# A change to a kernel

A Trainium2 kernel in raw Bass. Each change is traced through the code before it is run; then its result is given, and at the end why.

## The inputs

From the reference program:

~~~python
D_MODEL = 1024
BATCH = 1
SEQ = 256
DEPTH = 2
DEC_BATCH = 8
DEC_SEQ = 8
PAST_LEN = 1024
PAGE_SIZE = 128
N_A_LAYERS = DEPTH // 2
N_B_LAYERS = DEPTH - N_A_LAYERS
POOL_WINDOWS = (2, 4, 8, 16)
N_POOL_GROUPS = len(POOL_WINDOWS)
POOL_GROUP_DIM = D_MODEL // N_POOL_GROUPS
POOL_STATE = max(POOL_WINDOWS) - 1
N_HEADS = 16
HEAD_DIM = D_MODEL // N_HEADS
N_KV_HEADS = 4
HEADS_PER_KV = N_HEADS // N_KV_HEADS
CMP_BLOCK = 32
CMP_STRIDE = 16
CMP_HIDDEN = 2 * HEAD_DIM
SEL_BLOCK = 64
N_SEL = 16
WINDOW = 512
Q_BLOCK = 128
SEL_Q_BLOCK = 64
N_PAGED_SLOTS = 4
ROPE_THETA = 10000.0
SCALE = HEAD_DIM ** -0.5
N_GROUPS = 4
EXPERTS_PER_GROUP = 4
N_EXPERTS = N_GROUPS * EXPERTS_PER_GROUP
D_EXPERT = 512
TOP_K_INNER = 2
EPS = 1e-6
NEG = -1e30
TINY = 1e-30
BIG = 1e4
kernel_name = 'yoco_pool_nsa_hmoe_step'
~~~

The reference program's inputs, by name, type and shape:

~~~text
x_prompt: float32 [1, 256, 1024]
x_sample: float32 [8, 8, 1024]
state_pool: float32 [1, 8, 15, 1024]
cache_kv: float32 [80, 128, 4, 4, 64]
page_table: int32 [8, 8]
state_win: float32 [8, 512, 2, 4, 64]
norm_mix: float32 [2, 1024]
norm_ffn: float32 [2, 1024]
pool_w: float32 [1, 4, 256, 256]
pool_scale: float32 [1, 1024]
kv_norm: float32 [1024]
w_kv: float32 [1024, 1536]
k_norm: float32 [3, 64]
cmp_pe: float32 [2, 32, 64]
cmp_w1: float32 [2, 2048, 128]
cmp_b1: float32 [2, 128]
cmp_w2: float32 [2, 128, 64]
w_qg: float32 [1, 1024, 1072]
q_norm: float32 [1, 64]
w_o: float32 [1, 1024, 1024]
router_group: float32 [2, 1024, 4]
router_expert: float32 [2, 1024, 16]
w_gate_up: float32 [2, 16, 1024, 1024]
w_down: float32 [2, 16, 512, 1024]
~~~

## The kernel

This version passes the check below. Parts that the changes do not touch are left out, as marked.

~~~python
import math
from contextlib import ExitStack, contextmanager
import concourse.bass as bass
from concourse import mybir
F32 = mybir.dt.float32
F32R = mybir.dt.float32r
I32 = mybir.dt.int32
ALU = mybir.AluOpType
ACT = mybir.ActivationFunctionType
AX = mybir.AxisListType
P = 128
D = 1024
KD = D // P
SEQ, NSEQ, STEPS = 256, 8, 8
NEWTOK = NSEQ * STEPS
TOK = SEQ + NEWTOK
TILE_ROWS = (P, P, NEWTOK)
NT = len(TILE_ROWS)
# ... lines 19 to 33 left out
NE, NG, EPG, FE = 16, 4, 4, 512
CAP = 64
SCALE = HD ** -0.5
EPS = 1e-6
# ... lines 38 to 51 left out
class Map:
# ... lines 53 to 98 left out
    OTP = 38480
class Steps:
    def __init__(self, eng, sem, base=0):
        self.eng, self.sem, self.n, self.base = eng, sem, 0, base
    def add(self, ins):
        ins.then_inc(self.sem, 1)
        self.n += 1
        self.eng.wait_ge(self.sem, self.base + self.n)
# ... lines 107 to 110 left out
        M = {}
        M["H"] = sb("residual", [P, NT, D])
        M["C"] = sb("constants", [P, NCONST["C"]])
        M["gT"] = sb("gainsT", [P, 5, KD])
        M["stat"] = sb("row_stats", [P, 64])
# ... lines 116 to 121 left out
        M["ps"] = [ctx.enter_context(nc.psum_tensor(f"bank{i}", [P, 512], F32)) for i in range(8)]
        M["spill"] = nc.dram_tensor("ffn_input", [TOK, D], F32, kind="Internal").ap()
# ... lines 124 to 148 left out
def router_place(M):
    return piece(M, RING * 2 * D + KD * TOK, P, KD, 32)
def piece(M, at, *dims):
    v = M["arena"][0:dims[0], at:at + math.prod(dims[1:])]
    names = "abc"[:len(dims) - 1]
    return v.rearrange(f"p ({' '.join(names)}) -> p {' '.join(names)}", **dict(zip(names, dims[1:])))
def new_sem(nc, M, name):
    M["sems"].append(nc.alloc_semaphore(name))
    return M["sems"][-1]
# ... lines 158 to 160 left out
def const(M, name, rows=P):
    table, at, w = CONST[name]
    return M[table][0:rows, at:at + w]
def keep_streaming(nc, M, bank, n):
    for _ in range(n):
        nc.tensor.matmul(M["ps"][bank][:, 0:2 * P], const(M, "ident"), M["C"][:, 0:2 * P], start=True, stop=True)
def row_sums(act, scratch, stat, src, summed, rooted, scaled):
    for i, rows in enumerate(TILE_ROWS):
# ... lines 169 to 174 left out
PROMPT_TILES = (1, 0)
def pool_operands(M):
    A, at = M["A"], 6 * D
# ... lines 178 to 184 left out
    def __init__(self, nc, M):
        words = M["ring"][:, :, :, :].rearrange("p r a n -> p (r a n)")
        at = lambda unit, n: words[:, place_of(0, unit) * 2 * D:place_of(0, unit) * 2 * D + n]
        self.W1 = at(self.FREE + 4, 4096).rearrange("p (k h i n) -> p k h i n", k=2, h=2, i=8)
        self.RAW = [at(u, 4096).rearrange("p (g k n) -> p g k n", g=NPAGE, k=2) for u in (self.FREE + 2, self.FREE)]
        self.last = at(self.FREE, 512).rearrange("p (k n) -> p k n", k=2)
        self.pages_in = new_sem(nc, M, "page_ids_landed")
        self.w_in = [[new_sem(nc, M, f"ahead_weights_landed{k}{h}") for h in range(2)] for k in range(2)]
        self.raw_in = [new_sem(nc, M, f"ahead_pages_landed{s}") for s in range(len(HIDDEN_FIRST))]
        self.half_in = [[new_sem(nc, M, f"ahead_pages_landed0{k}_{odd}") for odd in range(2)] for k in range(2)]
        self.hidden, self.copied = new_sem(nc, M, "ahead_hidden_ready"), new_sem(nc, M, "ahead_hidden_copied")
        self.stored = [new_sem(nc, M, f"ahead_hidden_stored{s}") for s in range(len(HIDDEN_FIRST))]
# ... lines 197 to 232 left out
    def copy(self, nc, act, M, m, stage):
        act.wait_ge(self.hidden, m + 1)
        nc.scalar.copy(stage, M["ps"][6 + m % 2][:, 1:257]).then_inc(self.copied, 1)
# ... lines 236 to 238 left out
def pool_mixer(nc, I, O, M):
    A, H, XT, ps, ahead = M["A"], M["H"], M["XT"], M["ps"], M["ahead"]
    gain, pscale, SP, PM, PW = pool_operands(M)
    XN = A[:, 2 * D:5 * D].rearrange("p (i n) -> p i n", i=NT)
    at = 6 * D + NPOOL * NPM + NPOOL * 2 * GD
    scratch, prod = XN[:, 0, :], A[:, at:at + D]
    stat = M["stat"]
    S = STATE * NSEQ
    with ExitStack() as ctx:
        sem = lambda n: new_sem(nc, M, n)
        x_in = [sem(f"x_landed{i}") for i in range(NT)]
        gain_in, scale_in, mats_in, weights_in, consts_in = (sem("pool_gain_landed"), sem("pool_scale_landed"),
                                                             sem("pool_mats_landed"), sem("pool_weights_landed"),
                                                             sem("constants_landed"))
        cleared, summed, scaled, rooted = sem("stats_cleared"), sem("pool_summed"), sem("pool_scaled"), sem("pool_rooted")
        chain, xn_ready = sem("pool_chain"), sem("pool_xn_ready")
        mixed, mix_copied = sem("pool_mixed"), sem("pool_mix_copied")
        projected, added, stored = sem("pool_projected"), sem("pool_added"), sem("pool_stored")
# ... lines 257 to 378 left out
RING = 17
SHIFT = (6, 0)
PRELOADED = (1, 3, 4, 5, 8, 9, 10, 11, 12, 15)
EARLY = (0, 2, 6, 7, 13, 14, 16)
BATCH = 8
# ... lines 384 to 396 left out
    last = UNITS * PAIRS - 1
    return last - (place_of(layer, last) - place) % RING
def load_unit(sp, I, M, layer, n):
    pair, j = divmod(n, UNITS)
    if j < KD:
        src = I["gate_up_units"][layer, 2 * pair + j // 4, j % 4]
    else:
        src = I["down_units"][layer, 2 * pair + j % 2, (j - KD) // 2]
    sp.dma_start(M["ring"][:, place_of(layer, n)].rearrange("p a n -> p (a n)"), src).then_inc(M["unit_in"][n % RING], 16)
def ffn(nc, I, O, M, layer):
    with ExitStack() as ctx:
        def sb(name, shape, dtype=F32):
            return ctx.enter_context(nc.sbuf_tensor(f"ffn{layer}_{name}", shape, dtype))
        R = {
            "comb": sb("weights", [P, NT, NE]), "comb_over": sb("weights_over", [P, NT, NE]),
            "parts": sb("weight_parts_and_ident", [P, NT, TURNED], F32R), "member": sb("member", [P, NT, NE]),
            "rank": sb("rank", [P, NT, NE]), "list": sb("over_list", [1, 3 * NE]),
            "over": sb("over_ids", [1, MAXOVER + 1], I32),
            "xp": sb("x_parts", [P, 2, NT, D], F32R),
# ... lines 416 to 423 stand in the diff
        self.square, self.LT = space[:, 0:D], R["route"][:, 0:TOK]
        self.STAGE = space[:, D:D + 512].rearrange("p (k n) -> p k n", k=2)
        at, rows = RING * 2 * D, NT * (1 + NG)
        self.XT, self.WR = piece(M, at, P, KD, TOK), router_place(M)
        at += KD * TOK + KD * 32
        self.scratch = piece(M, at, P, D)
        self.above, self.equal = piece(M, at, P, rows, EPG, 2 * EPG), piece(M, at + rows * EPG * 2 * EPG, P, rows, EPG, EPG)
        self.T = router_tables(R)
        self.summed, self.scaled, self.rooted, self.chain = sem("summed"), sem("scaled"), sem("rooted"), sem("chain")
        self.high, self.low, self.turned = sem("high_ready"), sem("low_ready"), sem("turned")
        self.spilled = sem("rows_spilled")
        self.by_dve, self.by_act = sem("copied_by_dve"), sem("copied_by_act")
        self.columns, self.lt_ready = sem("logit_columns_ready"), sem("logit_columns_copied")
        self.logits, self.member_in, self.ranks = sem("logits_ready"), sem("members_ready"), sem("ranks_ready")
        self.w_scaled, self.scale_in = sem("router_weights_scaled"), sem("row_scales_ready")
        self.scored, self.compared = sem("logits_scaled"), sem("logits_compared")
    def sync(self, sp, I):
        M, ahead, layer = self.M, self.M["ahead"], self.layer
        def spill():
# ... lines 443 to 457 left out
    def scalar(self, act):
        nc, M, H, ps, stat, XP, XT = self.nc, self.M, self.M["H"], self.M["ps"], self.M["stat"], self.R["xp"], self.XT
# ... lines 460 to 465 left out
        def copy_high(i):
            r = slice(0, TILE_ROWS[i])
            act.activation(XP[r, 0, i, :], H[r, i, :], ACT.Copy, scale=stat[r, 12 + i:13 + i]).then_inc(self.high, 1)
        def copy_turned(i):
            rows = TILE_ROWS[i]
            act.wait_ge(self.turned, 2 * i + 2)
            nc.scalar.copy(XT[:, 4:8, i * P:i * P + rows],
                           ps[2 * i + 1][:, 0:4 * rows].rearrange("p (k t) -> p k t", k=4)).then_inc(self.by_act, 1)
# ... lines 474 to 490 left out
    def gpsimd(self):
        nc, M = self.nc, self.M
        clear_past(nc, M)
        nc.gpsimd.tensor_tensor(self.WR, self.WR, M["gT"][:, (1, 4)[self.layer], :].unsqueeze(2).broadcast_to([P, KD, 32]),
                                ALU.mult).then_inc(self.w_scaled, 1)
    def tensor(self, pe):
        nc, M, H, ps, layer = self.nc, self.M, self.M["H"], self.M["ps"], self.layer
        ident, ahead, member = const(M, "ident"), M["ahead"], self.R["member"]
        def turn(i):
            rows = TILE_ROWS[i]
            for half in range(2):
                for k in range(4):
                    c = 4 * half + k
                    last = pe.transpose(ps[2 * i + half][:, k * rows:(k + 1) * rows],
                                        H[0:rows, i, c * P:(c + 1) * P], ident[0:rows, 0:rows])
                last.then_inc(self.turned, 1)
        def score():
            pe.wait_ge(self.by_dve, NT)
            pe.wait_ge(self.by_act, NT)
            pe.wait_ge(self.w_scaled, 1)
            for k in range(KD):
                last = pe.matmul(ps[0][32 * (k % 4):32 * (k % 4) + 32, 0:TOK], self.WR[:, k, :], self.XT[:, k, :],
                                 start=(k < 4), stop=(k >= 4))
            last.then_inc(self.columns, 1)
        def rows_of_logits():
            pe.wait_ge(self.lt_ready, 1)
            for i, rows in enumerate(TILE_ROWS):
                last = pe.matmul(ps[1][0:rows, 32 * i:32 * i + NG + NE], self.LT[:, i * P:i * P + rows], const(M, "gather32"),
                                 start=True, stop=True)
            last.then_inc(self.logits, 1)
# ... lines 521 to 535 left out
        flat = member[:, :, :].rearrange("p i e -> p (i e)")
# ... lines 537 to 545 left out
    def vector(self, dve):
        nc, M, H, ps, stat, T, XT = self.nc, self.M, self.M["H"], self.M["ps"], self.M["stat"], self.T, self.XT
        st = Steps(dve, self.chain)
        V = nc.vector
        for i, rows in enumerate(TILE_ROWS):
# ... lines 551 to 565 left out
        V.tensor_tensor(T["L"][:, 0:2], cols[:, 0:2], wide(0, 2, slice(0, P)), ALU.mult).then_inc(self.scored, 1)
        few = slice(0, NEWTOK)
        V.tensor_tensor(T["L"][few, 2:3], cols[few, 2:3], wide(2, 3, few), ALU.mult).then_inc(self.scored, 1)
        dve.wait_ge(self.scored, 2)
        R3 = NT * (1 + NG)
        rows_of = T["L"].rearrange("p i (g e) -> p (i g) e", e=EPG)
        other = rows_of.unsqueeze(2).broadcast_to([P, R3, EPG, EPG])
        own = rows_of.unsqueeze(3).broadcast_to([P, R3, EPG, EPG])
        tie = const(M, "tie").rearrange("p (a b) -> p a b", a=EPG).unsqueeze(1).broadcast_to([P, R3, EPG, EPG])
# ... lines 575 to 579 left out
        place, top2 = T["place"], T["top2"]
        st.add(V.tensor_reduce(place.rearrange("p i (g e) -> p (i g) e", e=EPG), self.above, AX.X, ALU.add))
        V.tensor_scalar(top2, place, 2.0, None, ALU.is_lt).then_inc(self.compared, 1)
        V.tensor_scalar(T["ghot"], place[:, :, 0:NG], 0.0, None, ALU.is_equal).then_inc(self.compared, 1)
        dve.wait_ge(self.compared, 5)
        member, rank = self.R["member"], self.R["rank"]
        st.add(V.tensor_tensor(member[:, :, :].rearrange("p i (g e) -> p i g e", g=NG),
                               T["ghot"].unsqueeze(3).broadcast_to([P, NT, NG, EPG]),
                               top2[:, :, NG:].rearrange("p i (g e) -> p i g e", g=NG), ALU.mult))
        V.memset(member[NEWTOK:P, NT - 1, :], 0.0).then_inc(self.member_in, 1)
        self.low_part(dve, 0)
        dve.wait_ge(self.member_in, 1)
        dve.wait_ge(self.ranks, 1)
# ... lines 593 to 601 stand in the diff
def router_tables(R):
    at, T = [0], {}
    def take(name, *dims):
        n = NT
        for d in dims:
# ... lines 607 to 617 left out
    at[0] = max(at[0], TOK)
# ... lines 619 to 621 left out
def router_weights(nc, dve, M, R, exp_in, exp_out, ready, listed, chain):
    V, T = nc.vector, router_tables(R)
    st = Steps(dve, chain)
    comb, over, rank = R["comb"], R["comb_over"], R["rank"]
    parts = R["parts"][:, :, 0:2 * NE].rearrange("p i (e x) -> p i e x", x=2)
# ... lines 627 to 653 left out
    st.add(V.tensor_scalar(flag, R["total"][0:1, :], float(CAP), None, ALU.is_gt))
# ... lines 655 to 674 left out
def moe(nc, I, O, M, R, layer, space, front):
    H, ps, XP, RW = M["H"], M["ps"], R["xp"], M["ring"]
    ident, slots = const(M, "ident"), const(M, "slots")
# ... lines 678 to 680 left out
    with ExitStack() as ctx:
        def sb(name, shape, dtype=F32):
            return ctx.enter_context(nc.sbuf_tensor(f"moe{layer}_{name}", shape, dtype))
        SG = sb("gather", [P, NT, BATCH * CAP], F32R)
# ... lines 685 to 690 left out
        sem = lambda n: new_sem(nc, M, f"moe{layer}_{n}")
        sg, gathered, xs = sem("gather_ready"), sem("rows_gathered"), sem("gatheredT_ready")
# ... lines 693 to 695 left out
        total_in, gT, gi = sem("totals_copied"), M["gT"], (1, 4)[layer]
        down_half = sem("down_first_half")
        yh, yl, scattered, added = sem("down_high"), sem("down_low"), sem("scattered"), sem("added")
# ... lines 699 to 707 left out
        x_in, w_in, turn = sem("over_x_landed"), sem("over_weights_landed"), sem("over_turn")
# ... lines 709 to 712 left out
        listed, over_done, y_stored, comb, stat = (sem("over_listed"), sem("over_done"), sem("y_stored"), R["comb_over"],
                                                   M["stat"])
# ... lines 715 to 718 left out
        def over_list(eng, n, body, before=None, behind=None):
# ... lines 720 to 739 left out
        def _(sp):
# ... lines 741 to 776 left out
            if layer:
                for i, rows in enumerate(TILE_ROWS):
                    dst = O["y_prompt"][0, i * P:(i + 1) * P, :] if i < 2 else O["y_sample"].rearrange("b t d -> (b t) d")
# ... lines 780 to 783 left out
        def _(pe):
            def gather(b, c):
                n = KD * b + c
                if c == 0:
                    if b:
                        pe.wait_ge(st_ready, BP * b)
# ... lines 790 to 802 stand in the diff
                reach(pe, hid, e - 1)
                if e >= 4:
                    pe.wait_ge(added, NM * (e // 2 - 2) + (NM if e % 2 else 3))
                if x == 0:
# ... lines 807 to 919 left out
        def _(act):
            A = nc.scalar
# ... lines 922 to 954 left out
            def exps():
                T = router_tables(R)
# ... lines 957 to 975 left out
            def over_expert(k, e):
                for f in range(NF):
                    act.wait_ge(o_pair, k * NF + (f + 1))
                    act.activation(SO[:, f, :], ps[2 * f][:, 0:TOK], ACT.Silu).then_inc(o_silu, 1)
            over_list(act, over_count(act), over_expert)
        @block.gpsimd
        def _(pool):
            front.gpsimd()
        @block.vector
# ... lines 985 to 991 stand in the diff
                                R["rank"][:, i, BATCH * b:BATCH * (b + 1)].unsqueeze(2).broadcast_to([P, BATCH, CAP]),
                                ALU.is_equal).then_inc(sg, 1)
            def hidden_of(e):
# ... lines 995 to 1005 left out
            def down_low(p):
                for half in range(2):
                    dve.wait_ge(yh, 2 * p + half + 1)
                    V.scalar_tensor_tensor(YP[:, half, 1, :], ps[3 + half][:, :], WS[:, p % 2:p % 2 + 1],
                                           YP[:, half, 0, :].bitcast(F32), ALU.mult, ALU.subtract).then_inc(yl, 1)
            def add_sums(p, lo, hi):
                for m in range(lo, hi):
                    t, half = step(p, m)
                    rows = TILE_ROWS[t]
                    dve.wait_ge(scattered, NM * p + m + 1)
                    if p + m == 0:
                        dve.wait_ge(front.spilled, 16 * NT)
# ... lines 1018 to 1031 stand in the diff
                hidden_of(2 * p)
                hidden_of(2 * p + 1)
                if p:
# ... lines 1035 to 1041 stand in the diff
                for f in range(NF):
                    dve.wait_ge(o_silu, k * NF + (f + 1))
                    nc.vector.tensor_tensor(HO[:, f, :], ps[2 * f + 1][:, 0:TOK], SO[:, f, :], ALU.mult).then_inc(o_hid, 1)
                for t, rows in enumerate(TILE_ROWS):
# ... lines 1046 to 1083 left out
def stage_attention(nc, I, O, M):
# ... lines 1085 to 1087 left out
    M["cmp_small_in"] = new_sem(nc, M, "compression_small_landed")
    M["raw_in"] = [new_sem(nc, M, f"raw_pages_landed{s}") for s in range(2)]
    M["sequence_in"] = [new_sem(nc, M, f"sequence_landed{s}") for s in range(2)]
    M["gained"], M["rooted"] = new_sem(nc, M, "head_gains_entered"), new_sem(nc, M, "head_roots_ready")
    M["roped"] = new_sem(nc, M, "rows_roped")
    project(nc, I, O, M)
    past, M["sems"] = M["sems"], [M["wo_in"], M["wo_late"]]
    prompt = PromptHeads(nc, M)
# ... lines 1096 to 1101 stand in the diff
    KV4, WN2 = view(M, Map.KVROWS, NT, 4, NKV * HD), view(M, Map.WINROWS, NT, 2, NKV * HD)
    rows, r = TILE_ROWS[i], slice(0, TILE_ROWS[i])
    if i < NT - 1:
        to = [view(M, at, 2, HPG, SEQ)[:, :, :, i * P:(i + 1) * P] for at in (Map.QNT, Map.QRT)]
        keys = view(M, Map.KTP, 4, SEQ)[:, :, i * P:(i + 1) * P]
# ... lines 1107 to 1110 left out
    for src, at, dst in ((HEADS, 8, to[0]), (QR, 0, to[1])):
        for j in range(2):
            first = at + 2 * HPG * j
# ... lines 1114 to 1117 left out
def rotate_heads(nc, dve, st, M, i, gained, roped):
    V, stat, r = nc.vector, M["stat"], slice(0, TILE_ROWS[i])
    rows, KW = TILE_ROWS[i], NKV * HD
# ... lines 1121 to 1123 left out
    KV, WN = view(M, Map.KVROWS, NT, 4 * NKV * HD), view(M, Map.WINROWS, NT, 2 * NKV * HD)
# ... lines 1125 to 1132 left out
    dst = [(0, 4, KV[r, i, 2 * KW:3 * KW].rearrange("p (g d) -> p g d", g=NKV)),
           (4, 8, WN[r, i, 0:KW].rearrange("p (g d) -> p g d", g=NKV)), (8, 24, view(M, Map.QROPE, NT, NH, HD)[r, i])]
    for lo, first, second, op in ((0, x1, x2, ALU.subtract), (HD // 2, x2, x1, ALU.add)):
# ... lines 1136 to 1144 left out
def project(nc, I, O, M):
    XT, XT2, ps, stat = M["XT"], view(M, Map.XT2, KD, TOK), M["ps"], M["stat"]
    WKV, WQG = view(M, Map.WKV, 3, KD, 2 * NKV * HD), view(M, Map.WQG, KD, NH * HD + 3 * NH)
    H, gT, scratch = M["H"], M["gT"], view(M, Map.QROPE, D)
    HEADS = view(M, Map.HEADS, NT, 24, HD)
    KV, WN = view(M, Map.KVROWS, NT, 4 * NKV * HD), view(M, Map.WINROWS, NT, 2 * NKV * HD)
# ... lines 1151 to 1153 left out
    KW = NKV * HD
# ... lines 1155 to 1158 left out
    def place(i, m):
        n = i * NC + m
        return (ps[n % 8], slice(0, P)) if i < NT - 1 else (ps[4 + m // 2], slice(m % 2 * NEWTOK, m % 2 * NEWTOK + NEWTOK))
    ident = const(M, "ident")
    batches = head_batches(M, 0) + head_batches(M, 1)
    NB = len(batches)
    with ExitStack() as ctx:
        sem = lambda n: new_sem(nc, M, "proj_" + n)
        weights_in, gains_in = M["weights_in"], sem("gains_landed")
        product, copied, parts = sem("product_ready"), sem("product_copied"), sem("part_copied")
        squared, scaled = sem("squares_ready"), sem("mean_ready")
        gained, rooted = M["gained"], M["rooted"]
        chain, roped, kv_stored, stored = sem("chain"), M["roped"], sem("prompt_rows_stored"), M["rows_stored"]
        turned, by_act = sem("batch_turned"), sem("batch_copied_by_act")
# ... lines 1173 to 1360 left out
HIDDEN_HERE = tuple(b for b in range(NSEQ) if b not in HIDDEN_FIRST)
# ... lines 1362 to 1392 left out
    def __init__(self, nc, M):
        self.nc, self.ps = nc, M["ps"]
        self.QR, self.KT = view(M, Map.QRT, 2, HPG, SEQ), view(M, Map.KTP, 2, 2, SEQ)
        self.PP, self.sm = view(M, Map.PP, 4, 2, SEQ), view(M, Map.PSM, 2, 16)
        self.causal = const(M, "causal").rearrange("p (t k) -> p t k", t=2)
        sem = lambda n: new_sem(nc, M, "attp_" + n)
        self.score, self.masked, self.negmax, self.expd = (sem("scores_ready"), sem("scores_masked"), sem("negmax_ready"),
                                                           sem("exp_ready"))
        self.turned = sem("probs_turned")
        self.pairs = [(t, ((2 * j) * HPG + h, (2 * j + 1) * HPG + (h ^ 1))) for t in PROMPT_TILES for j in range(2)
                      for h in range(HPG)]
# ... lines 1404 to 1443 left out
def samples(nc, I, O, M, prompt):
# ... lines 1445 to 1481 left out
    with ExitStack() as ctx:
# ... lines 1483 to 1841 left out
        def _(act):
            A = nc.scalar
# ... lines 1844 to 1864 left out
            def square(b):
                act.wait_ge(cv_out, b + 1)
                if b:
                    act.wait_ge(ss, b)
                act.activation(SQ.rearrange("p j c -> p (j c)"), CKB, ACT.Square).then_inc(squared, 1)
# ... lines 1870 to 1884 left out
            def copy_turned(b, q):
                act.wait_ge(turned, 4 * b + q + 1)
                turns = ps[turn_bank(b, q)]
                if b and q == 0:
                    act.wait_ge(summed, b)
                if q < 3:
                    A.copy(PT[:, 4 * q:4 * q + 4, :].rearrange("p m t -> p (m t)"), turns[:, :]).then_inc(copied, 1)
                else:
                    A.copy(PT[:, 12, :], turns[:, 0:P])
                    A.copy(PT[0:NCS, 13, :], turns[0:NCS, P:2 * P]).then_inc(copied, 1)
# ... lines 1895 to 2018 left out
            def scales(b):
                s = b % 2
                dve.wait_ge(expd, 4 * b + 4)
                st.add(V.tensor_tensor(sm[:, s, 8:10], sm[:, s, 4:6], sm[:, s, 6:8], ALU.add))
                st.add(V.reciprocal(sm[:, s, 10:12], sm[:, s, 8:10]))
                st.add(V.tensor_tensor(sm[:, s, 12:14], sm[:, s, 10:12], GS[:, 1:3, b], ALU.mult))
# ... lines 2025 to 2130 left out
def attend_prompt(nc, I, M, prompt):
    ps, OT, OTS, H, gates = M["ps"], view(M, Map.OTP, KD, SEQ), sample_rows_out(M), M["H"], M["gates"]
# ... lines 2133 to 2137 left out
    ident = const(M, "ident")
# ... lines 2139 to 2141 left out
    NP = len(pairs)
    first, second = PROMPT_TILES
    def out_half(hd):
        return slice((hd % 2) * HD, (hd % 2) * HD + HD)
    with ExitStack() as ctx:
        sem = lambda n: new_sem(nc, M, "attp_" + n)
        masked, expd, turned = prompt.masked, prompt.expd, prompt.turned
# ... lines 2149 to 2166 stand in the diff
                t, heads = pairs[u]
                for x in range(2):
                    n = 2 * u + x
                    pe.wait_ge(scaled, 2 * n + 2)
                    if n >= 2:
                        pe.wait_ge(copied, n - 1)
                    for m in range(2 * (t + 1)):
                        br, kt = divmod(m, t + 1)
                        last = pe.transpose(ps[4 + x][:, m * P:(m + 1) * P], PP[:, n % 4, br, kt * P:(kt + 1) * P], ident)
                    last.then_inc(turned, 1)
# ... lines 2177 to 2201 left out
            def project(tile, half, k, bank):
                last = pe.matmul(ps[bank][:, :], OT[:, k, tile * P:(tile + 1) * P], WO[k][:, half * 512:(half + 1) * 512],
                                 start=(k == 0), stop=(k == KD - 1))
                if k == KD - 1:
                    last.then_inc(product, 1)
            for u in range(NP + 1):
                if u + 2 < NP:
                    prompt.scores(pe, u + 2)
                if u >= 1:
                    values(u - 1)
# ... lines 2212 to 2228 stand in the diff
                        pe.wait_ge(out, 2 * (NP - 4))
                    for half in range(2):
# ... lines 2231 to 2243 stand in the diff
                t, heads = pairs[u]
                w = 2 * (t + 1)
                for x in range(2):
                    n = 2 * u + x
                    act.wait_ge(turned, n + 1)
                    if x == 0 and u >= 2:
                        act.wait_ge(summed, u - 1)
                    nc.scalar.copy(PTP[:, n % 4, 0:w, :].rearrange("p m q -> p (m q)"), ps[4 + x][:, 0:w * P]).then_inc(copied, 1)
# ... lines 2252 to 2261 stand in the diff
            st = Steps(dve, chain)
            def after(u):
                t, (a, b) = pairs[u]
                s = u % 2
                dve.wait_ge(expd, 4 * (u + 1))
                st.add(V.reciprocal(sm[:, s, 12:16], sm[:, s, 4:8]))
                scale = sm[:, s, 12:16].rearrange("p (x b) -> p x b", x=2)
# ... lines 2269 to 2279 left out
            def add(src, tile, rows, half):
                hv = H[0:rows, tile, half * 512:(half + 1) * 512]
                V.tensor_tensor(hv, src, hv, ALU.add).then_inc(added, 1)
            for u in range(NP + 1):
# ... lines 2284 to 2288 left out
                    copy_out(u - 1)
                if u == 5:
                    dve.wait_ge(product, 1)
# ... lines 2292 to 2302 stand in the diff
def constant_tables():
    import numpy as np
    tables = {name: np.zeros((P, n), np.float32) for name, n in NCONST.items()}
    def put(name, a):
# ... lines 2307 to 2410 left out
~~~

## The check

Each version is built for the chip and then run in the instruction-level simulator with its race detector on. The run must end, and the outputs must be finite and agree with the reference within bounds. A version can fail by a data race, a semaphore race, a deadlock, NaN or inf, wrong values, a read of memory that it has not written, or a refusal by the build. The simulator fills memory that was never written with NaN and refuses most reads of bytes that still belong to an earlier tile. The race detector takes semaphore waits and drains, with what follows from them, as order. Queue order serves between TensorE's matmuls and transposes, except in the row-tile case below; on another engine it does not order a compute instruction's write after an earlier compute instruction's read, whatever the distance. It also counts as data races, when nothing orders them, two engines on one PSUM bank and 32-partition quadrant, reads included; two matmuls from different row tiles of one tiling mode into one bank and quadrant; and two Pool instructions in which different Q7 cores both read or both write the same 16 partitions, the cores being counted from each operand's start partition. A wait on an engine's compute instruction covers its earlier compute instructions. Most reads of SBUF or PSUM bytes last written under another tensor's name are refused, padding included.

## Change 1, to the kernel above

~~~diff
--- before.py
+++ after.py
@@ -416,8 +416,9 @@
             "route": sb("route", [P, ROUTE]), "total": sb("expert_totals", [1, NE]),
         }
         space = sb("space", [P, SPACE])
-        moe(nc, I, O, M, R, layer, space, Front(nc, M, R, layer, space))
+        moe(nc, I, O, M, R, layer, space, (Rest(nc, M, R, space) if layer else Front(nc, M, R, layer, space)))
 class Front:
+    TILES = (0, 1, 2)
     def __init__(self, nc, M, R, layer, space):
         sem = lambda n: new_sem(nc, M, f"front{layer}_" + n)
         self.nc, self.M, self.R, self.layer = nc, M, R, layer
@@ -593,9 +594,232 @@
         st.add(V.scalar_tensor_tensor(rank[:, :, :], ps[2][:, 0:NT * NE].rearrange("p (i e) -> p i e", i=NT), 1.0,
                                       member[:, :, :], ALU.add, ALU.mult))
         st.add(V.tensor_copy(rank[NEWTOK:P, NT - 1, :], rank[0:NEWTOK, NT - 1, :]))
+    def tables(self, dve, build_gather, total_in):
+        for i in range(NT):
+            build_gather(0, i)
+            if i:
+                self.low_part(dve, i)
+            else:
+                dve.wait_ge(self.ranks, 2)
+                self.nc.vector.tensor_copy(self.R["total"][0:1, :], self.M["ps"][3][0:1, 0:NE]).then_inc(total_in, 1)
+        dve.wait_ge(total_in, 1)
     def low_part(self, dve, i):
         H, XP, stat, rows = self.M["H"], self.R["xp"], self.M["stat"], TILE_ROWS[i]
         dve.wait_ge(self.high, i + 1)
+        dst = XP[0:rows, 1, i, :] if i < NT - 1 else XP[NEWTOK:P, 0, i, :]
+        self.nc.vector.scalar_tensor_tensor(dst, H[0:rows, i, :], stat[0:rows, 12 + i:13 + i],
+                                            XP[0:rows, 0, i, :].bitcast(F32), ALU.mult, ALU.subtract).then_inc(self.low, 1)
+def choose_experts(nc, dve, st, tie, n, L, above, equal, place, top2, ghot, member, compared):
+    V, rows = nc.vector, n * (1 + NG)
+    rows_of = L.rearrange("p i (g e) -> p (i g) e", e=EPG)
+    other = rows_of.unsqueeze(2).broadcast_to([P, rows, EPG, EPG])
+    own = rows_of.unsqueeze(3).broadcast_to([P, rows, EPG, EPG])
+    V.tensor_tensor(equal, other, own, ALU.is_equal).then_inc(compared, 1)
+    V.tensor_tensor(above[:, :, :, 0:EPG], other, own, ALU.is_gt).then_inc(compared, 1)
+    dve.wait_ge(compared, 1)
+    V.tensor_tensor(above[:, :, :, EPG:2 * EPG], equal,
+                    tie.rearrange("p (a b) -> p a b", a=EPG).unsqueeze(1).broadcast_to([P, rows, EPG, EPG]), ALU.mult)\
+        .then_inc(compared, 1)
+    dve.wait_ge(compared, 3)
+    st.add(V.tensor_reduce(place.rearrange("p i (g e) -> p (i g) e", e=EPG), above, AX.X, ALU.add))
+    V.tensor_scalar(top2, place, 2.0, None, ALU.is_lt).then_inc(compared, 1)
+    V.tensor_scalar(ghot, place[:, :, 0:NG], 0.0, None, ALU.is_equal).then_inc(compared, 1)
+    dve.wait_ge(compared, 5)
+    return V.tensor_tensor(member.rearrange("p i (g e) -> p i g e", g=NG), ghot.unsqueeze(3).broadcast_to([P, n, NG, EPG]),
+                           top2[:, :, NG:].rearrange("p i (g e) -> p i g e", g=NG), ALU.mult)
+class Lead:
+    def __init__(self, nc, M):
+        sem = lambda n: new_sem(nc, M, "lead_" + n)
+        self.nc, self.M = nc, M
+        at = RING * 2 * D
+        self.XT, self.WR = piece(M, at, P, KD, TOK), router_place(M)
+        at += KD * TOK + KD * 32
+        self.scratch, self.LT = piece(M, at, P, D), piece(M, at + D, P, TOK - P)
+        n, rows = NT - 1, (NT - 1) * (1 + NG)
+        parts = []
+        for dims in ((n, NG + NE), (rows, EPG, 2 * EPG), (rows, EPG, EPG), (n, NG + NE), (n, NG + NE), (n, NG), (n, NE)):
+            parts.append(piece(M, at, P, *dims))
+            at += math.prod(dims)
+        self.L, self.above, self.equal, self.place, self.top2, self.ghot, self.member = parts
+        self.router_in, self.w_scaled = sem("router_weights_landed"), sem("router_weights_scaled")
+        self.summed, self.scaled, self.rooted, self.scale_in = sem("summed"), sem("scaled"), sem("rooted"), sem("scales_ready")
+        self.turned, self.by_dve, self.by_act = sem("turned"), sem("copied_by_dve"), sem("copied_by_act")
+        self.columns, self.lt_ready, self.logits = sem("logit_columns_ready"), sem("logit_columns_copied"), sem("logits_ready")
+        self.chain, self.scored, self.compared = sem("chain"), sem("logits_scaled"), sem("logits_compared")
+        self.member_in = sem("members_ready")
+    def load_router(self, sp, I):
+        sp.dma_start(self.WR.rearrange("p k n -> p (k n)"), I["router_rows"][1]).then_inc(self.router_in, 16)
+    def scale_router(self, pool):
+        pool.wait_ge(self.router_in, 16)
+        self.nc.gpsimd.tensor_tensor(self.WR, self.WR, self.M["gT"][:, 4, :].unsqueeze(2).broadcast_to([P, KD, 32]), ALU.mult)\
+            .then_inc(self.w_scaled, 1)
+    def square(self, act, n, i):
+        rows, stat = TILE_ROWS[i], self.M["stat"]
+        act.activation(self.scratch[0:rows], self.M["H"][0:rows, i, :], ACT.Square, accum_out=stat[0:rows, i:i + 1])\
+            .then_inc(self.summed, 1)
+        act.wait_ge(self.summed, n + 1)
+    def turn(self, pe, i, banks):
+        rows, ps = TILE_ROWS[i], self.M["ps"]
+        per = KD // len(banks)
+        for n, bank in enumerate(banks):
+            for k in range(per):
+                c = n * per + k
+                last = pe.transpose(ps[bank][:, k * rows:(k + 1) * rows], self.M["H"][0:rows, i, c * P:(c + 1) * P],
+                                    const(self.M, "ident")[0:rows, 0:rows])
+            last.then_inc(self.turned, 1)
+    def copy_turned(self, act):
+        ps = self.M["ps"]
+        act.wait_ge(self.turned, 1)
+        self.nc.scalar.copy(self.XT[:, :, SEQ:TOK], ps[3][:, :].rearrange("p (k t) -> p k t", k=KD)).then_inc(self.by_act, 1)
+        act.wait_ge(self.turned, 3)
+        self.nc.scalar.copy(self.XT[:, 4:8, P:SEQ], ps[7][:, :].rearrange("p (k t) -> p k t", k=4)).then_inc(self.by_act, 1)
+    def score(self, pe):
+        pe.wait_ge(self.by_dve, 1)
+        pe.wait_ge(self.by_act, 2)
+        pe.wait_ge(self.w_scaled, 1)
+        for k in range(KD):
+            last = pe.matmul(self.M["ps"][4][32 * (k % 4):32 * (k % 4) + 32, 0:TOK - P], self.WR[:, k, :],
+                             self.XT[:, k, P:TOK], start=(k < 4), stop=(k >= 4))
+        last.then_inc(self.columns, 1)
+    def finish_rows(self, act):
+        stat = self.M["stat"]
+        act.wait_ge(self.scaled, 1)
+        act.activation(stat[:, 9:11], stat[:, 5:7], ACT.Sqrt).then_inc(self.rooted, 1)
+        act.wait_ge(self.columns, 1)
+        self.nc.scalar.copy(self.LT, self.M["ps"][4][:, 0:TOK - P]).then_inc(self.lt_ready, 1)
+    def rows_of_logits(self, pe):
+        pe.wait_ge(self.lt_ready, 1)
+        for n, rows in enumerate(TILE_ROWS[1:]):
+            last = pe.matmul(self.M["ps"][5][0:rows, 32 * n:32 * n + NG + NE], self.LT[:, n * P:n * P + rows],
+                             const(self.M, "gather32"), start=True, stop=True)
+        last.then_inc(self.logits, 1)
+    def scales(self, dve):
+        V, stat, ps = self.nc.vector, self.M["stat"], self.M["ps"]
+        dve.wait_ge(self.summed, 2)
+        V.memset(self.L, 0.0)
+        V.tensor_scalar(stat[:, 5:7], stat[:, 1:3], 1.0 / D, EPS, ALU.mult, ALU.add).then_inc(self.scaled, 1)
+        dve.wait_ge(self.turned, 2)
+        V.tensor_copy(self.XT[:, 0:4, P:SEQ], ps[2][:, :].rearrange("p (k t) -> p k t", k=4)).then_inc(self.by_dve, 1)
+    def choose(self, dve):
+        V, stat, ps, st = self.nc.vector, self.M["stat"], self.M["ps"], Steps(dve, self.chain)
+        dve.wait_ge(self.rooted, 1)
+        V.reciprocal(stat[:, 13:15], stat[:, 9:11]).then_inc(self.scale_in, 1)
+        dve.wait_ge(self.scale_in, 1)
+        dve.wait_ge(self.logits, 1)
+        for n, rows in enumerate(TILE_ROWS[1:]):
+            V.tensor_tensor(self.L[0:rows, n], ps[5][0:rows, 32 * n:32 * n + NG + NE],
+                            stat[0:rows, 13 + n:14 + n].broadcast_to([rows, NG + NE]), ALU.mult).then_inc(self.scored, 1)
+        dve.wait_ge(self.scored, 2)
+        st.add(choose_experts(self.nc, dve, st, const(self.M, "tie"), NT - 1, self.L, self.above, self.equal, self.place,
+                              self.top2, self.ghot, self.member, self.compared))
+        V.memset(self.member[NEWTOK:P, 1, :], 0.0).then_inc(self.member_in, 1)
+class Rest:
+    TILES = (1, 2, 0)
+    def __init__(self, nc, M, R, space):
+        sem = lambda n: new_sem(nc, M, "rest_" + n)
+        self.nc, self.M, self.R, self.lead = nc, M, R, M["lead"]
+        self.scratch = space[:, 0:D]
+        at, rows = D, 1 + NG
+        self.above = space[:, at:at + rows * EPG * 2 * EPG].rearrange("p (r a b) -> p r a b", r=rows, a=EPG)
+        at += rows * EPG * 2 * EPG
+        self.equal = space[:, at:at + rows * EPG * EPG].rearrange("p (r a b) -> p r a b", r=rows, a=EPG)
+        at += rows * EPG * EPG
+        self.LT = space[:, at:at + P]
+        self.T = router_tables(R)
+        self.summed, self.scaled, self.rooted, self.scale_in = sem("summed"), sem("scaled"), sem("rooted"), sem("scales_ready")
+        self.high, self.low, self.turned = sem("high_ready"), sem("low_ready"), sem("turned")
+        self.by_dve, self.by_act = sem("copied_by_dve"), sem("copied_by_act")
+        self.columns, self.lt_ready, self.logits = sem("logit_columns_ready"), sem("logit_columns_copied"), sem("logits_ready")
+        self.chain, self.compared, self.member_in = sem("chain"), sem("logits_compared"), sem("members_ready")
+        self.ranks, self.spilled, self.kept = sem("ranks_ready"), sem("rows_spilled"), sem("lead_tables_kept")
+    def sync(self, sp, I):
+        M = self.M
+        for n in EARLY:
+            load_unit(sp, I, M, 1, n)
+        for i, rows in enumerate(TILE_ROWS):
+            sp.dma_start(M["spill"][i * P:i * P + rows], M["H"][0:rows, i, :]).then_inc(self.spilled, 16)
+    def gpsimd(self):
+        for name, src in (("L", self.lead.L), ("place", self.lead.place), ("ghot", self.lead.ghot)):
+            self.nc.gpsimd.tensor_copy(self.T[name][:, 1:NT], src).then_inc(self.kept, 1)
+    def scalar(self, act):
+        nc, M, H, stat, XP = self.nc, self.M, self.M["H"], self.M["stat"], self.R["xp"]
+        def copy_high(i):
+            r = slice(0, TILE_ROWS[i])
+            act.activation(XP[r, 0, i, :], H[r, i, :], ACT.Copy, scale=stat[r, 12 + i:13 + i]).then_inc(self.high, 1)
+        copy_high(1)
+        act.wait_ge(self.turned, 2)
+        nc.scalar.copy(self.lead.XT[:, 4:8, 0:P], M["ps"][1][:, :].rearrange("p (k t) -> p k t", k=4)).then_inc(self.by_act, 1)
+        act.activation(self.scratch, H[:, 0, :], ACT.Square, accum_out=stat[:, 0:1]).then_inc(self.summed, 1)
+        act.wait_ge(self.scaled, 1)
+        act.activation(stat[:, 8:9], stat[:, 4:5], ACT.Sqrt).then_inc(self.rooted, 1)
+        copy_high(2)
+        act.wait_ge(self.scale_in, 1)
+        copy_high(0)
+    def tensor(self, pe):
+        nc, M, ps, lead = self.nc, self.M, self.M["ps"], self.lead
+        ident, ones, before, member = const(M, "ident"), const(M, "ones"), const(M, "before"), self.R["member"]
+        for half in range(2):
+            for k in range(4):
+                c = 4 * half + k
+                last = pe.transpose(ps[half][:, k * P:(k + 1) * P], M["H"][:, 0, c * P:(c + 1) * P], ident)
+            last.then_inc(self.turned, 1)
+        flat = lead.member[:, :, :].rearrange("p i e -> p (i e)")
+        pe.matmul(ps[2][:, 0:2 * NE], before, flat, start=True, stop=False, skip_group_check=True)
+        pe.matmul(ps[2][:, NE:2 * NE], ones, flat[:, 0:NE], start=False, stop=True, skip_group_check=True).then_inc(self.ranks, 1)
+        for bank in (3, 4):
+            for n in range(2):
+                pe.matmul(ps[bank][:, 0:NE], ones, lead.member[:, n, :], start=(n == 0), stop=False)
+        pe.wait_ge(self.by_dve, 1)
+        pe.wait_ge(self.by_act, 1)
+        for k in range(KD):
+            last = pe.matmul(ps[5][32 * (k % 4):32 * (k % 4) + 32, 0:P], lead.WR[:, k, :], lead.XT[:, k, 0:P],
+                             start=(k < 4), stop=(k >= 4))
+        last.then_inc(self.columns, 1)
+        pe.wait_ge(self.lt_ready, 1)
+        pe.matmul(ps[6][:, 0:NG + NE], self.LT, const(M, "gather32"), start=True, stop=True).then_inc(self.logits, 1)
+        keep_streaming(nc, M, 7, 4)
+        pe.wait_ge(self.member_in, 1)
+        pe.matmul(ps[3][:, 0:NE], before, member[:, 0, :], start=False, stop=True).then_inc(self.ranks, 1)
+        pe.matmul(ps[4][:, 0:NE], ones, member[:, 0, :], start=False, stop=True).then_inc(self.ranks, 1)
+    def vector(self, dve):
+        nc, M, ps, stat, T, lead = self.nc, self.M, self.M["ps"], self.M["stat"], self.T, self.lead
+        st, V, member, rank = Steps(dve, self.chain), nc.vector, self.R["member"], self.R["rank"]
+        dve.wait_ge(self.turned, 1)
+        V.tensor_copy(lead.XT[:, 0:4, 0:P], ps[0][:, :].rearrange("p (k t) -> p k t", k=4)).then_inc(self.by_dve, 1)
+        self.low_part(dve, 1)
+        dve.wait_ge(self.summed, 1)
+        V.tensor_scalar(stat[:, 4:5], stat[:, 0:1], 1.0 / D, EPS, ALU.mult, ALU.add).then_inc(self.scaled, 1)
+        dve.wait_ge(self.columns, 1)
+        V.tensor_copy(self.LT, ps[5][:, 0:P]).then_inc(self.lt_ready, 1)
+        dve.wait_ge(self.rooted, 1)
+        V.reciprocal(stat[:, 12:13], stat[:, 8:9]).then_inc(self.scale_in, 1)
+        dve.wait_ge(self.scale_in, 1)
+        dve.wait_ge(self.logits, 1)
+        st.add(V.tensor_tensor(T["L"][:, 0], ps[6][:, 0:NG + NE], stat[:, 12:13].broadcast_to([P, NG + NE]), ALU.mult))
+        choose_experts(nc, dve, st, const(M, "tie"), 1, T["L"][:, 0:1], self.above, self.equal, T["place"][:, 0:1],
+                       T["top2"][:, 0:1], T["ghot"][:, 0:1], member[:, 0:1, :], self.compared).then_inc(self.member_in, 1)
+        dve.wait_ge(self.ranks, 1)
+        st.add(V.scalar_tensor_tensor(rank[:, 1:NT, :], ps[2][:, 0:2 * NE].rearrange("p (i e) -> p i e", i=2), 1.0,
+                                      lead.member, ALU.add, ALU.mult))
+        st.add(V.tensor_copy(rank[NEWTOK:P, NT - 1, :], rank[0:NEWTOK, NT - 1, :]))
+    def tables(self, dve, build_gather, total_in):
+        V, ps, R = self.nc.vector, self.M["ps"], self.R
+        st = Steps(dve, self.chain, 5)
+        build_gather(0, 1)
+        self.low_part(dve, 2)
+        build_gather(0, 2)
+        dve.wait_ge(self.member_in, 1)
+        dve.wait_ge(self.ranks, 2)
+        st.add(V.scalar_tensor_tensor(R["rank"][:, 0, :], ps[3][:, 0:NE], 1.0, R["member"][:, 0, :], ALU.add, ALU.mult))
+        build_gather(0, 0)
+        self.low_part(dve, 0)
+        dve.wait_ge(self.ranks, 3)
+        V.tensor_copy(R["total"][0:1, :], ps[4][0:1, 0:NE]).then_inc(total_in, 1)
+        dve.wait_ge(total_in, 1)
+        dve.wait_ge(self.kept, 3)
+    def low_part(self, dve, i):
+        H, XP, stat, rows = self.M["H"], self.R["xp"], self.M["stat"], TILE_ROWS[i]
+        dve.wait_ge(self.high, self.TILES.index(i) + 1)
         dst = XP[0:rows, 1, i, :] if i < NT - 1 else XP[NEWTOK:P, 0, i, :]
         self.nc.vector.scalar_tensor_tensor(dst, H[0:rows, i, :], stat[0:rows, 12 + i:13 + i],
                                             XP[0:rows, 0, i, :].bitcast(F32), ALU.mult, ALU.subtract).then_inc(self.low, 1)
@@ -790,13 +1014,15 @@
                         pe.wait_ge(ws, 2 * BP * b)
                         pe.wait_ge(added, NM * (BP * b - 1))
                 reach(pe, xs, n - 2)
-                for part, i in ((0, 0), (1, 0), (0, 1), (1, 1), (0, 2)):
+                terms = [(part, i) for i in front.TILES for part in range(2 if i < NT - 1 else 1)]
+                for part, i in terms:
+                    at = front.TILES.index(i) + 1
                     if c == 0 and part == 0:
-                        pe.wait_ge(sg, NT * b + i + 1)
+                        pe.wait_ge(sg, NT * b + at)
                     if n == 0:
-                        pe.wait_ge(front.high if part == 0 and i < NT - 1 else front.low, i + 1)
+                        pe.wait_ge(front.high if part == 0 and i < NT - 1 else front.low, at)
                     last = pe.matmul(ps[5 + n % 3][:, 0:BATCH * CAP], XP[:, part, i, c * P:(c + 1) * P],
-                                     SG[:, i, :], start=(part + i == 0), stop=(i == 2))
+                                     SG[:, i, :], start=((part, i) == terms[0]), stop=((part, i) == terms[-1]))
                 last.then_inc(gathered, 1)
             def gate_up(e):
                 b, x = e // BATCH, e % BATCH
@@ -985,7 +1211,7 @@
         def _(dve):
             V = nc.vector
             def build_gather(b, i):
-                if i == 0:
+                if i == front.TILES[0]:
                     reach(dve, sturned, BP * b)
                 V.tensor_tensor(SG[:, i, :].rearrange("p (r k) -> p r k", r=BATCH),
                                 slots.unsqueeze(1).broadcast_to([P, BATCH, CAP]),
@@ -1018,14 +1244,7 @@
                     hv = H[0:rows, t, half * 512:(half + 1) * 512]
                     V.tensor_tensor(hv, scatter_bank(p, m)[0:rows, :], hv, ALU.add).then_inc(added, 1)
             front.vector(dve)
-            for i in range(NT):
-                build_gather(0, i)
-                if i:
-                    front.low_part(dve, i)
-                else:
-                    dve.wait_ge(front.ranks, 2)
-                    V.tensor_copy(R["total"][0:1, :], ps[3][0:1, 0:NE]).then_inc(total_in, 1)
-            dve.wait_ge(total_in, 1)
+            front.tables(dve, build_gather, total_in)
             V.tensor_copy(R["parts"][:, :, 2 * NE:], ident.unsqueeze(1).broadcast_to([P, NT, P])).then_inc(ident_in, 1)
             router_weights(nc, dve, M, R, exp_in, exp_out, weighed, listed, wchain)
             for p in range(PAIRS):
@@ -1035,7 +1254,7 @@
                     add_sums(p - 1, 0, NM)
                 slot_weights(p)
                 if (p + 1) % BP == 0 and p + 1 < PAIRS:
-                    for i in range(NT):
+                    for i in front.TILES:
                         build_gather((p + 1) // BP, i)
                 down_low(p)
             def over_expert(k, e):
@@ -1096,6 +1315,7 @@
     lasting, M["sems"] = M["sems"], [s for s in past if s not in (M["wo_in"], M["wo_late"])]
     samples(nc, I, O, M, prompt)
     M["past_sems"], M["sems"] = M["sems"], lasting
+    M["lead"] = Lead(nc, M)
     attend_prompt(nc, I, M, prompt)
 def head_batches(M, i):
     HEADS, QR = view(M, Map.HEADS, NT, 24, HD), view(M, Map.QROPE, NT, NH, HD)
@@ -2149,18 +2369,18 @@
         scaled, copied, summed, out, chain = (sem("scales_ready"), sem("turned_copied"), sem("values_summed"),
                                               sem("out_copied"), sem("chain"))
         product, shifted, added = sem("out_product_ready"), sem("out_product_shifted"), sem("out_product_added")
-        router_in = sem("router_weights_landed")
+        lead = M["lead"]
         block = ctx.enter_context(nc.Block())
         @block.gpsimd
         def _(pool):
             clear_past(nc, M)
+            lead.scale_router(pool)
         @block.sync
         def _(sp):
             load_output_weights(sp, I, M, 1)
+            lead.load_router(sp, I)
             for n in PRELOADED:
                 load_unit(sp, I, M, 1, n)
-            sp.dma_start(router_place(M).rearrange("p k n -> p (k n)"), I["router_rows"][1]).then_inc(router_in, 16)
-            sp.wait_ge(router_in, 16)
         @block.tensor
         def _(pe):
             def turn(u):
@@ -2212,17 +2432,15 @@
                 if 1 <= u < 5:
                     project_new(2 * u - 2)
                     project_new(2 * u - 1)
-                if 9 <= u < 13:
+                if u in (9, 10, 12, 13):
+                    half, part = divmod((9, 10, 12, 13).index(u), 2)
                     if u == 9:
                         pe.wait_ge(out, NP)
                         pe.wait_ge(added, 2)
-                    project(first, 0, 2 * u - 18, 3)
-                    project(first, 0, 2 * u - 17, 3)
-                if u >= 13:
-                    if u == 13:
+                    if u == 12:
                         pe.wait_ge(added, 3)
-                    project(first, 1, 2 * u - 26, 3)
-                    project(first, 1, 2 * u - 25, 3)
+                    for k in range(4 * part, 4 * part + 4):
+                        project(first, half, k, 3)
                 if u >= 14:
                     if u == 14:
                         pe.wait_ge(masked, 4 * (NP - 1))
@@ -2231,13 +2449,20 @@
                         project(second, half, u - 14, half)
                 if u < NP:
                     turn(u)
+                if u == NP - 1:
+                    pe.wait_ge(added, 4)
+                    lead.turn(pe, 2, (3,))
+                    pe.wait_ge(masked, 4 * NP)
+                    lead.turn(pe, 1, (2, 7))
+            pe.wait_ge(copied, 2 * NP)
+            lead.score(pe)
             project(second, 0, 3, 0)
             project(second, 1, 3, 1)
+            lead.rows_of_logits(pe)
             pe.wait_ge(out, 2 * NP)
             for half in range(2):
                 for k in range(4, KD):
                     project(second, half, k, half)
-            keep_streaming(nc, M, 4, 4)
         @block.scalar
         def _(act):
             def copy_turned(u):
@@ -2252,10 +2477,18 @@
             for u in range(NP):
                 if u + 1 < NP:
                     prompt.exps(act, u + 1)
+                if u == 8:
+                    act.wait_ge(added, 2)
+                    lead.square(act, 0, 2)
+                if u == NP - 1:
+                    act.wait_ge(added, 4)
+                    lead.square(act, 1, 1)
                 copy_turned(u)
                 if u == 4:
                     act.wait_ge(product, 1)
                     nc.scalar.copy(OWN[0:NEWTOK, :], ps[3][HD:2 * HD, :]).then_inc(shifted, 1)
+            lead.copy_turned(act)
+            lead.finish_rows(act)
         @block.vector
         def _(dve):
             V = nc.vector
@@ -2292,11 +2525,15 @@
                     add(ps[3][0:NEWTOK, :], 2, NEWTOK, 0)
                     dve.wait_ge(shifted, 1)
                     add(OWN[0:NEWTOK, :], 2, NEWTOK, 1)
-                if u == 12:
+                if u == 11:
                     dve.wait_ge(product, 2)
                     add(ps[3][:, :], first, P, 0)
-            dve.wait_ge(product, 3)
-            add(ps[3][:, :], first, P, 1)
+                if u == 14:
+                    dve.wait_ge(product, 3)
+                    add(ps[3][:, :], first, P, 1)
+                if u == NP - 1:
+                    lead.scales(dve)
+            lead.choose(dve)
             for half in range(2):
                 dve.wait_ge(product, 4 + half)
                 add(ps[half][:, :], second, P, half)
~~~

### Trace

1. Hunks in order.
- `ffn`: layer 1 takes `Rest` in place of `Front`.
- `Front`: gains `TILES` and `tables`, which holds the old inline loop.
- New `choose_experts`.
- New `Lead`: arena pieces from word 34816, `lead_*` semaphores, banks 2, 3, 4, 5 and 7.
- New `Rest`: banks 0 to 7 and `rest_*` semaphores, `rest_chain` among them.
- `gather` and `build_gather`: tile order now comes from `front.TILES`.
- `moe` vector block: calls `front.tables`.
- `stage_attention`: creates `Lead`.
- `attend_prompt`: router load and scaling move to `lead`. First-tile projection moves to u = 9, 10, 12, 13. Turns, score and logits are added on TensorE, squares and copies on ScalarE, scales and choice on VectorE. `keep_streaming` is removed.

2. `Front.tables` against the removed loop. i=0 builds, waits `ranks` 2 and copies the total; i=1 and 2 build and run `low_part`; then comes `total_in`. The lines have the same order and values, so layer 0 is unchanged.

3. `gather` terms. Front: (0,0),(1,0),(0,1),(1,1),(0,2), with `at` 1, 2, 3, as before. Rest with TILES (1,2,0): (0,1),(1,1),(0,2),(0,0),(1,0). `start` falls on (0,1) and `stop` on (1,0).
High increments are `copy_high(1)`, `copy_high(2)`, `copy_high(0)`, and lows are 1, 2, 0, so `at` matches both. Tile 2 waits low 2, and `low_part(2)` itself waits high 2, which covers both halves of its rows. The counts agree.

4. PSUM in `attend_prompt`, with NP = 2·2·4 = 16. `lead.turn(pe, 2, (3,))` waits `added` 4. The additions are two for tile 2, one at u=11 and one at u=14, and the last two read bank 3. Product 2 comes from TensorE at u=10 and product 3 from u=13, and VectorE reaches them at 11 and 14. TensorE at u=12 waits `added` 3, given at VectorE u=11. No cycle shows in the printed lines.

5. Banks 4 and 5. `pe.wait_ge(copied, 2 * NP)` asks for 32, and `copy_turned` gives 2 per u over 16 trips, so 32 is reached. Bank 4 is then free for `score` and bank 5 for `rows_of_logits`. Banks 2 and 7 are guarded by `masked` 64; the score bank choice is left out, so nothing is claimed about them.

6. Lead counts. `turned`: 1 for tile 2, then 2 and 3. VectorE waits 2 for bank 2, ScalarE waits 3 for bank 7. `by_dve` is 1, `by_act` 2, `compared` 5, `scored` 2. In `choose` the chain goes: the reduction in `choose_experts` waits 1, then the member product waits 2, on the same `Steps`. All are met.

7. Where do `scratch` and `LT` lie? `at` = 34816 + 2560 + 256 = 37632, so scratch is 37632..38656 and LT 38656..38848. `OTP = 38480` with KD·SEQ = 2048 words starts inside scratch, if `view` counts from the arena's first word; that line is left out.
On that assumption, `lead.square(act, 0, 2)` at u=8 writes partitions 0 to 63 of OT k=0, columns 0 to 175. Tile 1's columns 128 to 175 of k=0 are needed by `project(first, 0, 0, 3)` at u=9. That would spoil finite values. It remains a conditional suspicion.

8. LT against the same OT. It would cover part of k=0 and columns 0 to 111 of k=1. Those are read by `project(second, half, 0/1, half)` before `score`, and the LT copy waits `columns`. The Trainium skill's tensor engine page says matmuls complete in program order, so that write is ordered after those reads.

9. Rest's early tables. `choose_experts` with n=1: `compared` gets equal 1, greater 2, tie product 3, `top2` 4, `ghot` 5, and waits 1, 3, 5. The member product increments `member_in` to 1, on which TensorE waits. `ranks`: bank 2 gives 1, bank 3 gives 2, bank 4 gives 3, with waits 1, 2, 3. All are met.

10. Pool copies: three increments of `kept`, and `dve.wait_ge(self.kept, 3)`. They read lead tables left by the earlier stage and write tiles 1 and 2 of L, place and ghot, while VectorE writes index 0. The destinations are disjoint.

11. Does `Steps(dve, self.chain, 5)` in `Rest.tables` match what `Rest.vector` leaves? `Steps.add` increments by one and then runs `self.eng.wait_ge(self.sem, self.base + self.n)`. In `Rest.vector`:
- `st.add(V.tensor_tensor(T["L"][:, 0], ...))` gives chain 1.
- The only `st.add` inside `choose_experts`, the `tensor_reduce` into `place`, gives 2.
- The member product is returned and only gets `.then_inc(self.member_in, 1)`; no `st.add` surrounds it, unlike in `Lead.choose`.
- `st.add(V.scalar_tensor_tensor(rank[:, 1:NT, :], ...))` gives 3.
- `st.add(V.tensor_copy(rank[NEWTOK:P, ...]))` gives 4.
The chain therefore ends at 4, not 5.

12. Follow it on. `tables` runs `build_gather(0, 1)`, `low_part(2)`, `build_gather(0, 2)`, passes `member_in` 1 and `ranks` 2, then issues `st.add(... R["rank"][:, 0, :] ...)`. The increment takes the chain to 5; base 5 plus n=1 waits for 6.
Can another line raise `rest_chain`? `router_weights` uses `wchain`, and `Lead` uses `lead_chain`. `self.chain` of Rest is handed to nothing else printed. Inside `low_part` only `low` rises. So VectorE waits for 6 for ever.

13. What hangs with it. `build_gather(0, 0)` is never issued, so `sg` stops at 2. TensorE's first gather waits `sg` for tile 0 at 3 and stops too. The outputs of layer 1 are never finished.

14. Removed lines. `sp.wait_ge(router_in, 16)` goes, and `scale_router` takes the wait on Pool. `Rest.gpsimd` has no `clear_past`; the users of those semaphores after this point are not printed. `keep_streaming` carried no increment.

15. Weighing. The missing chain increment is certain on every schedule: four increments plus one meet a wait for six. The scratch overlap with OT rests on an unprinted `view`, and by itself would yield wrong numbers only at the end of a run that never ends. The forecast is a hang of VectorE in `Rest.tables`, in layer 1's feed-forward part.

Verdict before the run: it deadlocks (chance of passing: 3 in 100).

### Result

The version deadlocked.

~~~text
DeadlockException: Deadlock detected!
simulate(): machine quiescent with 20 timeline(s) still parked — deadlock:
  core 0 I-10053: parked on SemWait { wait: SyncWait { sync_type: semaphore, id: 221, ant_name: Some("rest_chain"), wait_mode: sem_ge_imm, wait_value: Some(6), wait_reg: None }, receive_overhead_ns: 7 }
  core 0 I-10482: parked on SemWait { wait: SyncWait { sync_type: semaphore, id: 96, ant_name: Some("barrier_Pool_Activation_PE_DVE_SP_gather"), wait_mode: sem_ge_imm, wait_value: Some(4), wait_reg: None }, receive_overhead_ns: 8 }
  core 0 I-8425: parked on SemWait { wait: SyncWait { sync_type: semaphore, id: 100, ant_name: Some("ffn1_unit_used"), wait_mode: sem_ge_imm, wait_value: Some(1), wait_reg: None }, receive_overhead_ns: 0 }
  core 0 I-8715: parked on SemWait { wait: SyncWait { sync_type: semaphore, id: 227, ant_name: Some("moe1_gather_ready"), wait_mode: sem_ge_imm, wait_value: Some(3), wait_reg: None }, receive_overhead_ns: 12 }
  core 0 I-9749: parked on SemWait { wait: SyncWait { sync_type: semaphore, id: 228, ant_name: Some("moe1_rows_gathered"), wait_mode: sem_ge_imm, wait_value: Some(1), wait_reg: None }, receive_overhead_ns: 8 }
[cut]
~~~

## Trying a fix

Steps 11 and 12 found it: I-10053 waits for `rest_chain` 6, where only 5 is reachable. `Rest.vector` leaves 4, so the base 5 in `Rest.tables` must be 4. `Lead.choose` shows no such slip. The member product already signals `member_in`. The message is cut.

~~~diff
--- before.py
+++ after.py
@@ -805,5 +805,5 @@
     def tables(self, dve, build_gather, total_in):
         V, ps, R = self.nc.vector, self.M["ps"], self.R
-        st = Steps(dve, self.chain, 5)
+        st = Steps(dve, self.chain, 4)
         build_gather(0, 1)
         self.low_part(dve, 2)
~~~

With base 4, the rank of tile 0 raises the chain from 4 to 5 and waits for 5, so `build_gather(0, 0)` follows and `sg` reaches 3. No count or space grows. The remaining risk is a fault that the hang hid: the conditional overlap of `scratch` with `OTP`, bank 4 being read late for the totals, or the missing `clear_past`. Each rests on left-out lines, so a pass is more likely than not. Chance of passing: 77 in 100.

The patched version failed with a data race.

~~~text
RaceCondition: Single-core race (core 0)
WRITE(arena) without proper synchronization with prior op READ(arena) which is Pool instruction #114, but this WRITE is only synchronized with Pool instructions through #113.
Prior Instruction I-10010 :  PL TensorCopy out=[dt.float32@ffn1_route_set+340:[[380, 128], [1, 40]]] in=[dt.float32@arena_set+37632:[[38912, 128], [1, 40]]]  update:S[rest_lead_tables_kept]++1
Current Instruction I-9759 : ACT Activation wait:S[moe1_rows_gathered]>=6 out=[dt.float32@arena_set+37376:[[38912, 128], [1, 512]]] in=[dt.float32@bank7_set:[[512, 128], [1, 512]], 0, dt.float32@gainsT_set+37:[[40, 128], [1, 1]], 0] func=ActivationFunctionType.Copy  update:S[moe1_gatheredT_ready]++1
~~~

### A second try, on top of the first

The first fault is gone: `rest_chain` no longer parks, and a fault that the hang hid now shows. Pool's I-10010 in `Rest.gpsimd` reads `lead.L`, 40 words of the arena from 37632. ScalarE's I-9759 writes words 37376 to 37887 there after waiting only for `moe1_rows_gathered` 6, so the two overlap. The change added these Pool reads, but only VectorE waits for `kept` 3, after its last `low` increment. The gathers wait for that increment but not for `kept`. The likely next copy, from 37888, would cover `place` at 38152 and `ghot` at 38232, the same slip. A repair has to order all three Pool reads before ScalarE's copies. `copy_high(0)` must precede them, since the first gather needs `low_part(0)`, so the wait belongs before it.

~~~diff
--- before.py
+++ after.py
@@ -755,4 +755,5 @@
         copy_high(2)
         act.wait_ge(self.scale_in, 1)
+        act.wait_ge(self.kept, 3)
         copy_high(0)
     def tensor(self, pe):
~~~

All three Pool copies raise `kept` without waiting for anything in this block, so 3 is reached and no cycle arises. The wait orders them before every later ScalarE write and, through `high` and `low`, before the first gather. Tables in `lead.member` are read by VectorE and TensorE before that gather's increment. What remains is the late read of bank 4 and the missing `clear_past`, both resting on left-out lines. Chance of passing: 77 in 100.

The patched version passed the check.

The pass confirms both edits together: base 4 ends the hang, and the wait on `kept` orders the Pool reads before ScalarE's copies. The patch cures both faults, but was not run on a chip. It gives up the freedom of `copy_high(0)` to run ahead of the Pool copies. VectorE's own wait on `kept` is now redundant. A wait on `kept` at the end of `Rest.tensor` would also order the reads before every gather. The second try's reason for the place of its wait is too strict: on ScalarE a wait directly after `copy_high(0)` would also order that engine's later copies after the Pool reads, and would leave `copy_high(0)` free, though VectorE's own wait would then not be redundant.

## Why change 1 failed

The first fault is decided by the code of `Steps.add`: it waits for its base plus its own count, so a literal base has to equal what the semaphore already holds. Before the change no `Steps` count was carried from one method to another in these lines, since the old inline loop made no `st.add`.

The second fault follows from the check's rule that semaphore waits, with what follows from them, give order. A write on one engine has to be ordered after another engine's earlier read of the same words. A wait by VectorE orders only what comes after it there, and the gathers that this ScalarE write waits for were not ordered after it. `Front.gpsimd` read only `WR` and `gT`, and `score` waits `w_scaled`, which ordered those reads ahead of the gathers.

A chip would hang on the first fault too: no printed instruction can raise the semaphore far enough, and the Trainium skill's page on debugging hangs lists unsatisfiable semaphore waits as a cause. Not run on a chip.

The trace in hindsight. The forecast was right. Steps 11 and 12 decided it, and step 13 agrees with the parked `moe1_gather_ready`. One detail of step 8 is false even on its own assumption: the part of k=0 that LT would cover is columns 176 to 255, which belong to tile 1 and are read by `project(first, half, 0, 3)`, not by `project(second, ...)`. Those reads also precede `score`, so its conclusion about the order stands.

Step 10 checked only the destinations of the Pool copies. It did not ask when their sources in the arena are written again, and the first try's run showed a race there. Step 15 weighed a single hidden risk, the overlap, and missed this one.

Step 7, the scratch overlap with OT, rested on an unprinted `view`. The race message gives the arena 38912 words a partition, and 38480 + 2048 is more than that, so `OTP` cannot be a word offset from the arena's start with all of OT inside the arena. The patched version has the same `Lead` pieces and squares, so its pass shows that this overlap does not fail the check; the deadlock alone did not settle it. Step 8 shares that assumption. Step 5 left banks 2 and 7 to unprinted lines, and step 14 left the missing `clear_past` in `Rest.gpsimd` open; neither place is altered in the patched version.

To carry over. When a running semaphore count is carried from one method to another as a literal base, count every increment the first method really makes, helpers included, and note which returned instructions are not wrapped in the counting call. When a change adds a read of reused memory, also check that the next writer, on whichever engine, is ordered after that read.
